# A change to a kernel

A Trainium2 kernel in raw Bass. Each change is traced through the code before it is run; then its result is given, and at the end why.

## The inputs

From the reference program:

~~~python
D_MODEL = 1024
BATCH = 1
SEQ = 256
DEPTH = 2
DEC_BATCH = 8
DEC_SEQ = 4
PAST_LEN = 2048
PAGE_SIZE = 128
N_A_LAYERS = DEPTH // 2
N_B_LAYERS = DEPTH - N_A_LAYERS
N_DENSE = (DEPTH + 1) // 2
N_MOE = DEPTH // 2
CONV_CH = D_MODEL
CONV_W = 31
HEAD_DIM = 64
N_HEADS = D_MODEL // HEAD_DIM
N_KV_HEADS = 4
GROUP = N_HEADS // N_KV_HEADS
WINDOW = 128
BLOCK = WINDOW
NUM_BUCKETS = 32
MAX_DISTANCE = 128
D_FF = 2816
N_EXPERTS = 8
TOP_K = 2
D_FF_EXPERT = 3584
EPS = 1e-6
kernel_name = 'yoco_conformer_swa_sink_moe_step'
_drawn_inputs = setup_inputs
def setup_inputs(seed: int = 0) -> dict:
    key = jax.random.key(seed)
    ks = iter(jax.random.split(key, 40))
    def nrm(shape, scale):
        return jax.random.normal(next(ks), shape, jnp.float32) * scale
    def gain(shape):
        return 1.0 + nrm(shape, 0.02)
    HD = N_HEADS * HEAD_DIM
    return {
        'x_prompt': nrm((BATCH, SEQ, D_MODEL), 1.0),
        'x_sample': nrm((DEC_BATCH, DEC_SEQ, D_MODEL), 1.0),
        'state_conv': nrm((N_A_LAYERS, DEC_BATCH, CONV_W - 1, CONV_CH), 0.5),
        'cache_k_win': nrm((DEC_BATCH, WINDOW, N_KV_HEADS, HEAD_DIM), 1.0),
        'cache_v_win': nrm((DEC_BATCH, WINDOW, N_KV_HEADS, HEAD_DIM), 1.0),
        'g_conv_norm': gain((N_A_LAYERS, D_MODEL)),
        'w_pw1': nrm((N_A_LAYERS, D_MODEL, 2 * CONV_CH), D_MODEL ** -0.5),
        'b_pw1': nrm((N_A_LAYERS, 2 * CONV_CH), 0.02),
        'w_dw': nrm((N_A_LAYERS, CONV_W, CONV_CH), CONV_W ** -0.5),
        'b_dw': nrm((N_A_LAYERS, CONV_CH), 0.02),
        'g_ln': gain((N_A_LAYERS, CONV_CH)),
        'b_ln': nrm((N_A_LAYERS, CONV_CH), 0.02),
        'w_pw2': nrm((N_A_LAYERS, CONV_CH, D_MODEL), CONV_CH ** -0.5),
        'b_pw2': nrm((N_A_LAYERS, D_MODEL), 0.02),
        'g_kv_norm': gain((D_MODEL,)),
        'w_kv': nrm((D_MODEL, 2 * N_KV_HEADS * HEAD_DIM), D_MODEL ** -0.5),
        'g_k_norm': gain((HEAD_DIM,)),
        'g_attn_norm': gain((N_B_LAYERS, D_MODEL)),
        'w_q': nrm((N_B_LAYERS, D_MODEL, HD), D_MODEL ** -0.5),
        'g_q_norm': gain((N_B_LAYERS, HEAD_DIM)),
        'sinks': nrm((N_B_LAYERS, N_HEADS), 1.0),
        'w_o': nrm((N_B_LAYERS, HD, D_MODEL), HD ** -0.5),
        'rel_bias': nrm((NUM_BUCKETS, N_HEADS), 0.5),
        'g_ffn_norm': gain((N_DENSE, D_MODEL)),
        'w_gate': nrm((N_DENSE, D_MODEL, D_FF), D_MODEL ** -0.5),
        'w_up': nrm((N_DENSE, D_MODEL, D_FF), D_MODEL ** -0.5),
        'w_down': nrm((N_DENSE, D_FF, D_MODEL), D_FF ** -0.5),
        'g_moe_norm': gain((N_MOE, D_MODEL)),
        'w_router': nrm((N_MOE, D_MODEL, N_EXPERTS), D_MODEL ** -0.5),
        'w_e_gate': nrm((N_MOE, N_EXPERTS, D_MODEL, D_FF_EXPERT), D_MODEL ** -0.5),
        'w_e_up': nrm((N_MOE, N_EXPERTS, D_MODEL, D_FF_EXPERT), D_MODEL ** -0.5),
        'w_e_down': nrm((N_MOE, N_EXPERTS, D_FF_EXPERT, D_MODEL), D_FF_EXPERT ** -0.5),
    }
def setup_inputs(seed=0):
    import zlib
    import numpy as np
    out = dict(_drawn_inputs(seed))
    spreads = {}
    factors = {'g_kv_norm': 8.09,
     'g_attn_norm': 27.073,
     'g_q_norm': 35.761,
     'sinks': 18.446,
     'g_ffn_norm': 3.633,
     'b_ln': 2.754,
     'g_moe_norm': 8.0}
    for name, (base, spread) in spreads.items():
        noise = np.random.default_rng([zlib.crc32(name.encode()), seed]).standard_normal(out[name].shape)
        drawn = base * np.exp(spread * noise) if base else spread * noise
        out[name] = __import__('jax').numpy.asarray(drawn.astype(out[name].dtype))
    for name, factor in factors.items():
        out[name] = (out[name] * factor).astype(out[name].dtype)
    return out
~~~

## The kernel

This version passes the check below. Parts that the changes do not touch are left out, as marked.

~~~python
from contextlib import ExitStack
import numpy as np
import concourse.bass as bass
from concourse import mybir
F32 = mybir.dt.float32
F32R = mybir.dt.float32r
I32 = mybir.dt.int32
ALU = mybir.AluOpType
ACT = mybir.ActivationFunctionType
AX = mybir.AxisListType
P = 128
D = 1024
KT_D = D // P
SEQ, NB, DS = 256, 8, 4
NS = NB * DS
T = SEQ + NS
TT = [(0, 128), (128, 128), (256, NS)]
CW = 31
HD, NH, NKV, GR = 64, 16, 4, 4
WIN = 128
FF, FE, NE, TOP_K = 2816, 3584, 8, 2
# ... lines 22 to 27 left out
CH = 256
NCH = FE // CH
# ... lines 30 to 32 left out
SLOTS = 128
PASSES = -(-T // SLOTS)
GATES_AT = KT_D + 2
# ... lines 36 to 72 left out
def build(nc, io):
    with ExitStack() as ctx:
        def sb(name, shape, dt=F32, stack=ctx):
            return stack.enter_context(nc.sbuf_tensor(name, shape, dt))
        def sem(name):
            return ctx.enter_context(nc.semaphore(name))
        bank = [ctx.enter_context(nc.psum_tensor(f"bank{i}", [P, 512], F32)) for i in range(8)]
        STAT, MEAN = bank[7], bank[6]
# ... lines 81 to 83 left out
        X = sb("X", [P, KT_D, T])
# ... lines 85 to 93 left out
        def phase(*tensors):
            phases[0] += 1
            with ExitStack() as stack:
                return [sb(f"{n}_{phases[0]}", s, dt, stack) for n, s, dt in tensors]
# ... lines 98 to 111 left out
        _, _, Q, K, V, KC, VC, small, G_hi, G_lo = phase(
            *attn, ("G_hi", [P, KT_D, T], F32R), ("G_lo", [P, KT_D, T], F32R))
        bias, S, pT, SS, bias_o = phase(
# ... lines 115 to 118 left out
        bias_c = raw_flat[:, 1024:1024 + WIN]
        bias_n = small[:, 0, 28:28 + DS]
        r_tok = small[:, 1, 28:31]
        pTc = sq[:].rearrange("p a t -> p (a t)")[:, 0:512]
# ... lines 123 to 138 stand in the diff
            return vec[:, a:a + n]
        def c(name):
            return con[:, CON[name][0]:CON[name][1]]
        ident = c("ident")
        router = vec[:, VEC["router"][0]:VEC["router"][1]].rearrange("p (k e) -> p k e", k=KT_D)
        landed = [sem(f"landed{i}") for i in range(LAND)]
        hi_done = sem("hi_done")
        split = sem("split")
        used = sem("used")
        d_hi_done = sem("d_hi_done")
        d_split = sem("d_split")
        d_used = sem("d_used")
        in_vec, in_con, in_rel, in_state = (sem(n) for n in ("in_vec", "in_con", "in_rel", "in_state"))
        in_x = [sem(f"in_x{i}") for i in range(4)]
        sq_ready, sq_summed, sd_ready, rr_ready = (sem(n) for n in
                                                   ("sq_ready", "sq_summed", "sd_ready", "rr_ready"))
        raw_ready, h_hi_ready = sem("raw_ready"), sem("h_hi_ready")
        h_ready = [sem("h_ready_even"), sem("h_ready_odd")]
        dve_seq = sem("dve_seq")
        rel_sum, rb_ready, rb_stored = sem("rel_sum"), sem("rb_ready"), sem("rb_stored")
        sig_ready, u_ready = sem("sig_ready"), sem("u_ready")
        diag_ready, diag_used, cv_done, cp_ready = (sem(n) for n in ("diag_ready", "diag_used", "cv_done", "cp_ready"))
        in_dw, cs_ready, cg_ready = (sem(n) for n in ("in_dw", "cs_ready", "cg_ready"))
        tap_ready, tap_added = sem("tap_ready"), sem("tap_added")
        win_ready, c_ready, mean_ready, xc_ready, ln_ready = (
            sem(n) for n in ("win_ready", "c_ready", "mean_ready", "xc_ready", "ln_ready"))
        pw2_done, x_conv = sem("pw2_done"), sem("x_conv")
        g_scaled, silu_ready, a_raw, a_hi_ready, a_ready = (
            sem(n) for n in ("g_scaled", "silu_ready", "a_raw", "a_hi_ready", "a_ready"))
        down_done, x_ffn = sem("down_done"), sem("x_ffn")
        kq_done, kq_sq, kq_ms, kq_sd, kq_ready = (
            sem(n) for n in ("kq_done", "kq_sq", "kq_ms", "kq_sd", "kq_ready"))
        v_done, v_ready, in_kc, in_vc = sem("v_done"), sem("v_ready"), sem("in_kc"), sem("in_vc")
        in_bias = [sem("in_bias0"), sem("in_bias1")]
        sc_done, s_ready, nm_ready, es_arg, p_ready, pn_ready = (
            sem(n) for n in ("sc_done", "s_ready", "nm_ready", "es_arg", "p_ready", "pn_ready"))
        pT_done, pT_ready, pv_done, o_hi_ready, o_ready = (
            sem(n) for n in ("pT_done", "pT_ready", "pv_done", "o_hi_ready", "o_ready"))
        kq_copied = sem("kq_copied")
        qz_zero, kq_scaled, rt_done, rt_ready = (sem(n) for n in ("qz_zero", "kq_scaled", "rt_done", "rt_ready"))
        qz_ready, kc_ready, in_bias_s = sem("qz_ready"), sem("kc_ready"), sem("in_bias_s")
        wo_done, x_attn = sem("wo_done"), sem("x_attn")
# ... lines 181 to 187 stand in the diff
            sem(n) for n in ("esilu_ready", "he_ready", "heT_done", "heT_hi_ready", "heT_ready"))
        oe_ready, y_done, y_added = (
            sem(n) for n in ("oe_ready", "y_done", "y_added"))
        stored, conv_stored, kv_stored = sem("stored"), sem("conv_stored"), sem("kv_stored")
# ... lines 192 to 196 left out
        OUT_STEPS = [i for i, _step in enumerate(STEPS) if _step is None or _step[0] % 2 == 1]
# ... lines 198 to 202 left out
        def h_number(a, k):
            return KT_D * a + k if a < 3 else 3 * KT_D + 2 * k + (a - 3)
        def toeplitz(head, n_heads, rows, first, cols):
# ... lines 206 to 211 stand in the diff
            for i in range(4):
                sp.dma_start(X[:, 2 * i:2 * i + 2, :], io["x"][:, 2 * i:2 * i + 2, :]).then_inc(in_x[i], 16)
            for n in range(DENSE):
# ... lines 215 to 220 left out
            def expert_pass(first_trip):
                with sp.Fori(0, NE) as e:
# ... lines 223 to 240 left out
            n_trips = sp.value_load(trips[0:1, 1:2], min_val=NE, max_val=PASSES * NE)
            for half in range(2):
                sp.wait_ge(y_added, n_trips * KT_D + 4 * (half + 1))
                sp.dma_start(io["y"][:, 4 * half:4 * half + 4, :], X[:, 4 * half:4 * half + 4, :]).then_inc(stored, 16)
# ... lines 245 to 248 left out
        def _(pe):
# ... lines 250 to 284 left out
            for m, j in enumerate(range(DVE_CONV, KT_D)):
# ... lines 286 to 297 left out
                pe.sem_inc(cv_done, 1)
# ... lines 299 to 395 left out
            for t in range(KT_D):
# ... lines 397 to 407 left out
                if t % 2:
                    pe.wait_ge(kq_done, 2 + t + 1)
                    pe.sem_inc(used, 1)
# ... lines 411 to 444 left out
            def attend(s):
                pe.wait_ge(pn_ready, s + 1)
                for m in range(TURNS[s], TURNS[s + 1]):
# ... lines 448 to 450 left out
                    for g in range(GR):
                        out = bank[4 + m % 2][:, P * g:P * g + P]
                        if STEPS[s] is None:
                            src = SS[:, g, 0:WIN] if kb == 0 else SS[:, g, WIN:WIN + NS]
# ... lines 455 to 489 left out
                    scores(s + 2)
                attend(s)
            def route_sums(k):
# ... lines 493 to 500 stand in the diff
                last.then_inc(sq_summed, 1)
                for i, (t0, nt) in enumerate(TT):
# ... lines 503 to 509 stand in the diff
                for i, (t0, nt) in enumerate(TT):
                    last = pe.transpose(bank[4 + i][0:nt, P * (k % 4):P * (k % 4) + P], Hm[:, k, t0:t0 + nt], ident)
                if k % 4 == 3:
                    last.then_inc(htok_done, 1)
            pe.wait_ge(o_ready, len(OUT_STEPS))
            for d in range(KT_D):
# ... lines 516 to 522 left out
                if d % 2:
                    pe.wait_ge(wo_done, d + 1)
                    pe.sem_inc(used, 1)
# ... lines 526 to 529 left out
            pe.sem_inc(d_used, 2)
# ... lines 531 to 534 left out
            sel = lg[:, 1]
            pe.wait_ge(sel_ready, 1)
            for i, (t0, nt) in enumerate(TT):
                for j in range(i + 1):
                    m = TT[j][1]
                    pe.matmul(STAT[0:nt, 32 + NE * i:32 + NE * i + NE], (c("before") if j == i else c("ones"))[0:m, 0:nt],
                              sel[0:m, j, :], start=(j == 0), stop=(j == i))
            for j in range(3):
# ... lines 543 to 563 stand in the diff
                pe.wait_ge(oe_ready, trip * 2 + 2)
# ... lines 565 to 571 stand in the diff
                    pe.wait_ge(split, trip * (2 * NCH) + n + 1)
                    for k in range(4):
                        kk = 4 * h + k
                        last = mm3(bank[ch % 2][:, :], (xe_hi[:, kk * P:kk * P + P], xe_lo[:, kk * P:kk * P + P]),
# ... lines 576 to 578 left out
                def turn(ch):
                    pe.wait_ge(he_ready, trip * NCH + ch + 1)
                    for k in range(2):
                        last = pe.transpose(bank[6][:, P * k:P * k + P], he[:, P * k:P * k + P], ident)
                    last.then_inc(heT_done, 1)
                def down(ch):
                    pe.wait_ge(heT_ready, trip * NCH + ch + 1)
                    if ch == 0:
                        pe.wait_ge(oe_ready, trip * 2 + 2)
                    pe.wait_ge(d_split, trip * NCH + ch + 1 + 2)
                    for h in range(2):
                        for k in range(2):
                            a = D * k + 512 * h
                            last = mm3(bank[2 + h][:, :], (heT_hi[:, P * k:P * k + P], heT_lo[:, P * k:P * k + P]),
                                       (d_hi[ch % 2][:, a:a + 512], d_lo[ch % 2][:, a:a + 512]),
                                       ch == 0 and k == 0, ch == NCH - 1 and k == 1)
                    last.then_inc(d_used, 1)
# ... lines 596 to 599 left out
                for ch in range(NCH):
                    if ch + 1 < NCH:
                        gate_up(ch + 1, 0)
                        turn(ch)
# ... lines 604 to 621 stand in the diff
        def _(act):
            act.dma_start(con[:], io["con"]).then_inc(in_con, 16)
            act.dma_start(vec[:], io["vec"]).then_inc(in_vec, 16)
            n_hi = 0
            def hi_to(m):
                nonlocal n_hi
                while n_hi < min(m, DENSE):
# ... lines 629 to 633 left out
                    act.copy(w_hi[n % RING][:, 0:cols], land[n % LAND][:, 0:cols]).then_inc(hi_done, 1)
                    n_hi += 1
            def square(q, src, k):
                if KT_D * q + k >= 2:
                    act.wait_ge(sq_summed, KT_D * q + k - 1)
                act.activation(sq[:, k % 2, :], src[:, k, :], ACT.Square).then_inc(sq_ready, 1)
            def root(q):
                act.wait_ge(sq_summed, KT_D * (q + 1))
                act.activation(sd[:], STAT[:, 0:T], ACT.Sqrt, bias=c("eps")).then_inc(sd_ready, 1)
            def h_hi(a, k, dst):
                m = h_number(a, k)
                act.wait_ge(raw_ready, m + 1)
                act.copy(dst[:, k, :], raw[:, m % RAW, :]).then_inc(h_hi_ready, 1)
# ... lines 647 to 655 left out
            def tap(w):
                act.wait_ge(u_ready, 1)
                x, scale = Up[:, 0, w:w + SEQ], w_dw[:, 0, w:w + 1]
                if w == 0:
                    act.activation(C[:, 0, 0:SEQ], x, ACT.Identity, scale=scale, bias=v("b_dw", 0)).then_inc(tap_ready, 1)
                else:
                    if w > 4:
                        act.wait_ge(tap_added, w - 4)
                    act.activation(prod[:, w % 4, :], x, ACT.Identity, scale=scale).then_inc(tap_ready, 1)
# ... lines 665 to 704 left out
            for half in range(2):
                for i in range(FH):
# ... lines 707 to 713 left out
                    act.copy(A_hi[:, f % (FH + 1), :], raw[:, f % RAW, :]).then_inc(a_hi_ready, 1)
# ... lines 715 to 730 left out
            def head_square(i):
                src = K[:, i, :] if i < 2 else Q[:, i - 2, :]
# ... lines 733 to 751 left out
            act.copy(r_tok[0:NS, 2:3], bank[6][0:NS, 2:3]).then_inc(rt_ready, 1)
# ... lines 753 to 799 left out
            for s in range(len(STEPS)):
# ... lines 801 to 806 left out
                for m in range(TURNS[s], TURNS[s + 1]):
# ... lines 808 to 810 left out
                    if STEPS[s] is not None:
                        act.copy(pT[:, m % 2, :], bank[4 + m % 2][:, :]).then_inc(pT_ready, 1)
                    elif m == TURNS[s]:
                        act.copy(pTc, bank[4 + m % 2][:, :]).then_inc(pT_ready, 1)
                    else:
                        act.copy(pTn, bank[4 + m % 2][0:NS, :]).then_inc(pT_ready, 1)
                if s == 0:
                    act.wait_ge(kq_ready, 2 + KT_D)
                    per_head = P * RLEN
                    for two in range(2):
                        for dst, first, cols in ((bias_c, P - 1, WIN), (bias_n, 2 * P - 1, DS)):
                            act.dma_start(dst[64 * two:64 * two + 64, :],
                                          bass.AP(tensor=io["rel_rows"].tensor, offset=first,
                                                  ap=[[per_head, NH], [RLEN - 1, DS], [1, cols]])).then_inc(in_bias_s, 16)
            o_hi(len(STEPS) - 1)
            def expert_hi(trip, ch, j):
                u = 3 * ch + j
                act.wait_ge(landed[(DENSE + u) % LAND], trip * (16 * UPE // LAND) + 16 * ((DENSE + u) // LAND + 1))
                if j < 2:
                    n = DENSE + 2 * ch + j
                    act.wait_ge(used, trip * (2 * NCH) + n - RING + 1)
                    act.copy(w_hi[n % RING][:], land[(DENSE + u) % LAND][:]).then_inc(hi_done, 1)
                else:
                    act.wait_ge(d_used, trip * NCH + ch + 1)
                    act.copy(d_hi[ch % 2][:], land[(DENSE + u) % LAND][:]).then_inc(d_hi_done, 1)
            def h_tok(h):
# ... lines 837 to 844 stand in the diff
                if k % 2 and k < KT_D - 1:
                    expert_hi(0, *FIRST_UNITS[k // 2])
                if k == 5:
                    h_tok(0)
            act.wait_ge(lg_done, 1)
            act.activation(rt[:], STAT[:, 0:3], ACT.Sqrt, bias=c("eps")).then_inc(sd_ready, 1)
# ... lines 851 to 856 stand in the diff
            act.wait_ge(route_ready, 1)
            n_trips = act.value_load(trips[0:1, 1:2], min_val=NE, max_val=PASSES * NE)
            def xe_split(first, h):
                act.wait_ge(gathered, first + h + 1)
                act.copy(xe_hi[:, 512 * h:512 * h + 512], bank[4 + h][:, :]).then_inc(xe_hi_ready, 1)
            xe_split(0, 0)
            xe_split(0, 1)
            with act.Fori(0, n_trips) as trip:
                for ch in range(NCH):
                    act.wait_ge(used, trip * (2 * NCH) + DENSE + 2 * ch + 2)
                    act.activation(silu_g[:], bank[ch % 2][:, 0:CH], ACT.Silu).then_inc(esilu_ready, 1)
                    if ch == GATES_AT + 1:
                        act.wait_ge(PT_done, trip + 1)
                        act.copy(PT[:, :], bank[7][:, 0:T]).then_inc(PT_ready, 1)
# ... lines 871 to 876 left out
                    act.wait_ge(d_used, trip * NCH + ch + 2)
                    act.copy(heT_hi[:], bank[6][:, 0:CH]).then_inc(heT_hi_ready, 1)
# ... lines 879 to 881 left out
                    elif ch + 2 == NCH:
                        with act.If(trip < n_trips - 1):
                            expert_hi(trip, ch + 2, 0)
                            expert_hi(trip, ch + 2, 1)
                    else:
                        with act.If(trip < n_trips - 1):
                            xe_split((trip + 1) * 2, 1)
                            expert_hi(trip, ch + 2, 0)
# ... lines 890 to 896 stand in the diff
        def _(dve):
            count = [0]
            def seq(ins):
                count[0] += 1
                ins.then_inc(dve_seq, 1)
                dve.wait_ge(dve_seq, count[0])
            n_lo = 0
            def lo_to(m):
                nonlocal n_lo
                while n_lo < min(m, DENSE):
# ... lines 907 to 909 left out
                    dve.tensor_tensor(w_lo[n % RING][:, 0:cols], land[n % LAND][:, 0:cols],
                                      w_hi[n % RING][:, 0:cols].bitcast(F32), ALU.subtract).then_inc(split, 1)
                    n_lo += 1
            def inverse_root(q):
                dve.wait_ge(sd_ready, q + 1)
                dve.reciprocal(rr[:], sd[:]).then_inc(rr_ready, 1)
                dve.wait_ge(rr_ready, q + 1)
            def h_lo_odd(a, k, hi, lo):
                m = h_number(a, k)
                dve.wait_ge(h_hi_ready, m + 1)
                dve.tensor_tensor(lo[:, k, :], raw[:, m % RAW, :], hi[:, k, :].bitcast(F32),
                                  ALU.subtract).then_inc(h_ready[1], 1)
            def gained(a, gain, k):
                m = h_number(a, k)
                dve.wait_ge(h_ready[m % 2], m // 2 - 1)
                dve.tensor_scalar(raw[:, m % RAW, :], X[:, k, :], v(gain, k), None, ALU.mult).then_inc(raw_ready, 1)
# ... lines 926 to 930 left out
            for k in range(KT_D):
# ... lines 932 to 934 left out
                dve.scalar_tensor_tensor(out=raw[:, m % RAW, :], in0=X[:, k, :], scalar=v("g_conv", k), in1=rr[:],
                                         op0=ALU.mult, op1=ALU.mult).then_inc(raw_ready, 1)
# ... lines 937 to 941 left out
            def tap(j, w):
# ... lines 943 to 951 left out
                else:
                    dve.wait_ge(dve_seq, tap_done[w % 2])
                    ins = dve.scalar_tensor_tensor(out=acc, in0=x, scalar=w_dw[:, j, w:w + 1], in1=acc,
# ... lines 955 to 958 left out
                if w == CW - 1:
                    dve.wait_ge(dve_seq, count[0])
                    dve.tensor_tensor(C[:, j, 0:SEQ], C[:, j, 0:SEQ], odd[:], ALU.add).then_inc(c_ready, 1)
            def sample_conv(j):
# ... lines 963 to 965 left out
                dve.tensor_scalar(out, out, v("b_dw", j), None, ALU.add).then_inc(cs_ready, 1)
# ... lines 967 to 969 left out
            for j in range(KT_D):
# ... lines 971 to 977 left out
                dve.scalar_tensor_tensor(out=Up[:, j, CW - 1:CW - 1 + SEQ], in0=bank[2 * (j % 2)][:, 0:SEQ],
                                         scalar=v("b_a", j), in1=gate_s[:, j % 2, 0:SEQ],
                                         op0=ALU.add, op1=ALU.mult).then_inc(u_ready, 1)
# ... lines 981 to 1075 left out
            def soft_args(s):
                sm = small[:, s % 2, :]
                dve.wait_ge(sc_done, s + 1)
                if STEPS[s] is None:
# ... lines 1080 to 1082 left out
                    for h in range(2):
                        src = bank[2 * (s % 2) + h][:, 0:2 * (WIN + NS)].rearrange("p (a s) -> p a s", a=2)
# ... lines 1085 to 1092 left out
                    dve.tensor_scalar(sm[:, 4:8], sm[:, 0:4], -1.0, None, ALU.mult).then_inc(nm_ready, 1)
                    dve.wait_ge(nm_ready, s + 1)
                    dve.tensor_scalar(sm[:, 12:16], sm[:, 4:8], v("sink_row"), None, ALU.add).then_inc(es_arg, 1)
# ... lines 1096 to 1112 left out
                dve.tensor_scalar(sm[:, 4:8], sm[:, 0:4], -1.0, None, ALU.mult).then_inc(nm_ready, 1)
                dve.tensor_tensor(sm[:, 12:16], v("sinks", GR * n, GR), sm[:, 0:4],
                                  ALU.subtract).then_inc(es_arg, 1)
# ... lines 1116 to 1155 left out
            o_lo(len(STEPS) - 1)
            def expert_lo(trip, ch, j):
                n, slot = DENSE + 2 * ch + j, (DENSE + 3 * ch + j) % LAND
                dve.wait_ge(hi_done, trip * (2 * NCH) + n + 1)
# ... lines 1160 to 1167 stand in the diff
                dve.wait_ge(x_attn, d + 1)
                dve.tensor_scalar(Hm[:, d, :], X[:, d, :], v("g_moe", d), None, ALU.mult).then_inc(hm_ready, 1)
                if d % 2 and d < KT_D - 1:
# ... lines 1171 to 1177 stand in the diff
            seq(dve.tensor_reduce(top[:, 0:3], LG, AX.X, ALU.max))
            dve.tensor_tensor(DIFF, LG, top[:, 0:3].unsqueeze(2).to_broadcast([P, 3, NE]),
                              ALU.subtract).then_inc(lg_ready, 1)
            other = LG.unsqueeze(2).to_broadcast([P, 3, NE, NE])
            mine = LG.unsqueeze(3).to_broadcast([P, 3, NE, NE])
            tie = c("tie").rearrange("p (e f) -> p e f", e=NE).unsqueeze(1).to_broadcast([P, 3, NE, NE])
            dve.tensor_tensor(cmp_[:, 0], other, mine, ALU.is_gt)
            seq(dve.tensor_tensor(cmp_[:, 1], other, mine, ALU.is_equal))
            seq(dve.tensor_tensor(cmp_[:, 1], cmp_[:, 1], tie, ALU.mult))
            seq(dve.tensor_tensor(cmp_[:, 0], cmp_[:, 0], cmp_[:, 1], ALU.add))
            seq(dve.tensor_reduce(TMP, cmp_[:, 0], AX.X, ALU.add))
# ... lines 1189 to 1191 left out
            seq(dve.tensor_tensor(EX, EX, SEL, ALU.mult))
            seq(dve.tensor_reduce(top[:, 4:7], EX, AX.X, ALU.add))
            seq(dve.reciprocal(top[:, 4:7], top[:, 4:7]))
            seq(dve.tensor_tensor(COMB, EX, top[:, 4:7].unsqueeze(2).to_broadcast([P, 3, NE]), ALU.mult))
            seq(dve.tensor_scalar(TMP, SEL, -NOT_HERE, NOT_HERE, ALU.mult, ALU.add))
            dve.wait_ge(pos_done, 1)
            dve.tensor_tensor(TMP[:, 0:2, :], TMP[:, 0:2, :], STAT[:, 32:32 + 2 * NE].rearrange("p (i e) -> p i e", i=2), ALU.add)
            seq(dve.tensor_tensor(TMP[0:NS, 2, :], TMP[0:NS, 2, :], STAT[0:NS, 32 + 2 * NE:32 + 3 * NE], ALU.add))
            for p in range(PASSES):
                dve.tensor_copy(gate_of[:, :, NE * p:NE * p + NE], COMB)
# ... lines 1202 to 1216 stand in the diff
            seq(dve.tensor_tensor(top[:, 11:12], top[:, 9:10], top[:, 10:11], ALU.add))
            seq(dve.tensor_scalar(top[:, 12:13], top[:, 11:12], float(NE), None, ALU.mult))
            dve.tensor_copy(trips[0:1, 0:2], top[0:1, 11:13]).then_inc(route_ready, 1)
            dve.wait_ge(route_ready, 1)
            n_trips = dve.value_load(trips[0:1, 1:2], min_val=NE, max_val=PASSES * NE)
            def xe_rest(first, h):
                dve.wait_ge(xe_hi_ready, first + h + 1)
                dve.tensor_tensor(xe_lo[:, 512 * h:512 * h + 512], bank[4 + h][:, :],
                                  xe_hi[:, 512 * h:512 * h + 512].bitcast(F32), ALU.subtract).then_inc(xe_ready, 1)
            def add_back(trip, k, src=bank[7]):
                dve.wait_ge(y_done, trip * KT_D + k + 1)
                dve.tensor_tensor(X[:, k, :], src[:, 0:T], X[:, k, :], ALU.add).then_inc(y_added, 1)
# ... lines 1229 to 1231 left out
            with dve.Fori(0, n_trips) as trip:
                for ch in range(NCH):
                    dve.wait_ge(esilu_ready, trip * NCH + ch + 1)
                    dve.tensor_tensor(he[:], silu_g[:], bank[ch % 2][:, CH:2 * CH], ALU.mult).then_inc(he_ready, 1)
# ... lines 1236 to 1243 left out
                    dve.tensor_tensor(heT_lo[:], bank[6][:, 0:CH], heT_hi[:].bitcast(F32),
                                      ALU.subtract).then_inc(heT_ready, 1)
# ... lines 1246 to 1248 left out
                    elif ch + 2 == NCH:
                        with dve.If(trip < n_trips - 1):
                            expert_lo(trip, ch + 2, 0)
                            expert_lo(trip, ch + 2, 1)
                    else:
                        with dve.If(trip < n_trips - 1):
                            xe_rest((trip + 1) * 2, 1)
                            expert_lo(trip, ch + 2, 0)
# ... lines 1257 to 1264 stand in the diff
        def _(pool):
            def h_lo_even(a, tiles, hi, lo):
                for k in tiles:
                    pool.wait_ge(h_hi_ready, h_number(a, k) + 1)
                    pool.tensor_tensor(lo[:, k, :], raw[:, h_number(a, k) % RAW, :], hi[:, k, :].bitcast(F32),
                                       ALU.subtract).then_inc(h_ready[0], 1)
            def diagonals(m):
                for g, taps in enumerate(GROUPS):
                    if m >= 1:
                        pool.wait_ge(diag_used, len(GROUPS) * (m - 1) + g + 1)
                    pool.tensor_tensor(diag[:, g, 0:len(taps), :],
                                       ident.unsqueeze(1).to_broadcast([P, len(taps), P]),
                                       w_dw[:, DVE_CONV + m, taps[0]:taps[-1] + 1].unsqueeze(2).to_broadcast(
                                           [P, len(taps), P]), ALU.mult).then_inc(diag_ready, 1)
# ... lines 1279 to 1287 left out
            def add_tap(w):
# ... lines 1289 to 1292 left out
                pool.tensor_tensor(out, out, prod[:, w % 4, :], ALU.add).then_inc(cg_ready if w == CW - 1 else tap_added, 1)
            for j in range(KT_D):
# ... lines 1295 to 1300 left out
                pool.tensor_tensor(win[:], windows, w_dw[:, j, :].unsqueeze(1).unsqueeze(1).to_broadcast(
                    [P, NB, DS, CW]), ALU.mult).then_inc(win_ready, 1)
# ... lines 1303 to 1316 left out
            for f in range(FT):
                pool.wait_ge(a_hi_ready, f + 1)
                pool.tensor_tensor(A_lo[:, f % (FH + 1), :], raw[:, f % RAW, :],
                                   A_hi[:, f % (FH + 1), :].bitcast(F32), ALU.subtract).then_inc(a_ready, 1)
# ... lines 1321 to 1323 left out
            for i in range(2 + KT_D):
                dst = K[:, i, :] if i < 2 else Q[:, i - 2, :]
                pool.wait_ge(kq_copied, i + 1)
                pool.tensor_tensor(dst, dst, rr[:], ALU.mult).then_inc(kq_scaled, 1)
# ... lines 1328 to 1342 left out
            pool.dma_start(bass.AP(tensor=io["v_s"].tensor, offset=(WIN - DS) * 256,
                                   ap=[[WIN * 256, NB], [256, DS], [1, 256]]), V[0:NS, 2, :]).then_inc(kv_stored, 16)
            def expert_lo(trip, ch):
                slot = (DENSE + 3 * ch + 2) % LAND
# ... lines 1347 to 1353 stand in the diff
            n_trips = pool.value_load(trips[0:1, 1:2], min_val=NE, max_val=PASSES * NE)
            with pool.Fori(0, n_trips) as trip:
                for ch in range(NCH):
# ... lines 1357 to 1362 stand in the diff
    n = np.maximum(dist, 0)
    exact = 16
    large = exact + (np.log(np.maximum(n, 1) / exact) / np.log(128 / exact) * (32 - exact)).astype(np.int32)
    return np.where(n < exact, n, np.minimum(large, 31)).astype(np.int32)
def _constants():
# ... lines 1368 to 1372 left out
    put("ident", np.eye(P))
    put("mean_d", 1.0 / D)
# ... lines 1375 to 1394 left out
    ch = lambda a: a.reshape(KT_D, P).T
# ... lines 1396 to 1466 left out
~~~

## The check

Each version is built for the chip and then run in the instruction-level simulator with its race detector on. The run must end, and the outputs must be finite and agree with the reference within bounds. A version can fail by a data race, a semaphore race, a deadlock, NaN or inf, wrong values, a read of memory that it has not written, or a refusal by the build. The simulator fills memory that was never written with NaN and refuses most reads of bytes that still belong to an earlier tile.

## Change 1, to the kernel above

~~~diff
--- before.py
+++ after.py
@@ -123,16 +123,17 @@
         pTn = stats[:].rearrange("p a t -> p (a t)")[0:NS, 0:512]
         moe = [("d_hi0", [P, UNIT], F32R), ("d_hi1", [P, UNIT], F32R),
                ("d_lo0", [P, UNIT], F32R), ("d_lo1", [P, UNIT], F32R),
-               ("H_tok", [P, 3, D], F32), ("pick", [P, 3, SLOTS], F32), ("PG", [P, 3, SLOTS], F32),
-               ("PT", [SLOTS, T], F32), ("slot_of", [P, 3, PASSES * NE + 1], F32),
+               ("oe_hi", [SLOTS, D], F32R), ("oe_lo", [SLOTS, D], F32R), ("pick", [P, 3, SLOTS], F32),
+               ("PT", [SLOTS, T], F32R), ("tok", [P, 3, 2], F32), ("slot_row", [SLOTS, 1], I32),
+               ("slot_gate", [SLOTS, 1], F32), ("slot_of", [P, 3, PASSES * NE + 1], F32),
                ("gate_of", [P, 3, PASSES * NE + 1], F32), ("lg", [P, 6, 3, NE], F32), ("rt", [P, 3], F32),
                ("cmp", [P, 2, 3, NE, NE], F32), ("top", [P, 16], F32), ("trips", [1, 2], I32)]
-        (d_hi0, d_hi1, d_lo0, d_lo1, H_tok, pick, PG, PT, slot_of, gate_of, lg, rt, cmp_, top, trips,
-         xe_hi, xe_lo, silu_g, he, heT_hi, heT_lo, oe) = phase(
-            *moe, ("xe_hi", [P, D], F32R), ("xe_lo", [P, D], F32R), ("silu_g", [P, CH], F32),
-            ("he", [SLOTS, CH], F32), ("heT_hi", [P, CH], F32R), ("heT_lo", [P, CH], F32R),
-            ("oe", [SLOTS, D], F32))
-        Hm = phase(*moe, ("Hm", [P, KT_D, T], F32))[-1]
+        (d_hi0, d_hi1, d_lo0, d_lo1, oe_hi, oe_lo, pick, PT, tok, slot_row, slot_gate, slot_of, gate_of, lg, rt,
+         cmp_, top, trips, xe_hi, xe_lo, xt, silu_g, he, heT_hi, heT_lo) = phase(
+            *moe, ("xe_hi", [P, D], F32R), ("xe_lo", [P, D], F32R), ("xt", [SLOTS, D], F32),
+            ("silu_g", [P, CH], F32), ("he", [SLOTS, CH], F32), ("heT_hi", [P, CH], F32R), ("heT_lo", [P, CH], F32R))
+        Hm, H_tok, zero_row = phase(*moe, ("Hm", [P, KT_D, T], F32), ("H_tok", [P, 3, D], F32),
+                                    ("zero_row", [1, D], F32))[-3:]
         d_hi, d_lo = [d_hi0, d_hi1], [d_lo0, d_lo1]
         def v(name, k=0, n=1):
             a = VEC[name][0] + k
@@ -181,7 +182,10 @@
         hm_ready, lg_done, lg_ready, htok_done, htok_ready, ex_ready, sel_ready, pos_done, route_ready = (
             sem(n) for n in ("hm_ready", "lg_done", "lg_ready", "htok_done", "htok_ready", "ex_ready",
                              "sel_ready", "pos_done", "route_ready"))
-        PG_ready = sem("PG_ready")
+        h_stored, rt_inverse, htok_scaled, rows_placed, rows_ready, gates_ready, xt_ready, oe_hi_ready, zero_made, pick_zero, zero_stored = (
+            sem(n) for n in ("h_stored", "rt_inverse", "htok_scaled", "rows_placed", "rows_ready", "gates_ready",
+                             "xt_ready", "oe_hi_ready", "zero_made", "pick_zero",
+                             "zero_stored"))
         P_ready, gathered, xe_hi_ready, xe_ready, PT_done, PT_ready = (
             sem(n) for n in ("P_ready", "gathered", "xe_hi_ready", "xe_ready", "PT_done", "PT_ready"))
         esilu_ready, he_ready, heT_done, heT_hi_ready, heT_ready = (
@@ -206,6 +210,7 @@
             per_head = P * RLEN
             return bass.AP(tensor=io["rel_rows"].tensor, offset=head * per_head + first,
                            ap=[[RLEN - 1, rows], [per_head, n_heads], [1, cols]])
+        h_rows = nc.dram_tensor("h_rows", [T + 1, D], F32, kind="Internal").ap()
         block = ctx.enter_context(nc.Block())
         @block.sync
         def _(sp):
@@ -493,8 +498,8 @@
                 pe.wait_ge(sq_ready, KT_D * 4 + k + 1)
                 pe.wait_ge(hm_ready, k + 1)
                 if k == 0:
-                    pe.wait_ge(PT_ready, 1)
-                    pe.matmul(STAT[:, 0:32], ident, PT[:, 0:32], start=True, stop=False)
+                    pe.wait_ge(pick_zero, 1)
+                    pe.matmul(STAT[:, 0:32], ident, pick[:, 0, 0:32], start=True, stop=False)
                 for i, (t0, nt) in enumerate(TT):
                     last = pe.matmul(STAT[0:nt, i:i + 1], sq[:, k % 2, t0:t0 + nt], c("mean_d")[:, 0:1],
                                      start=False, stop=False)
@@ -503,7 +508,7 @@
                     last = pe.matmul(STAT[0:nt, 8 + NE * i:8 + NE * i + NE], Hm[:, k, t0:t0 + nt], router[:, k, :],
                                      start=False, stop=False)
                 if k == KT_D - 1:
-                    pe.matmul(STAT[:, 0:32], ident, PT[:, 0:32], start=False, stop=True).then_inc(lg_done, 1)
+                    pe.matmul(STAT[:, 0:32], ident, pick[:, 0, 0:32], start=False, stop=True).then_inc(lg_done, 1)
             def to_tokens(k):
                 if k >= 4:
                     pe.wait_ge(htok_ready, 3)
@@ -543,21 +548,24 @@
                 m = TT[j][1]
                 last = pe.matmul(STAT[:, 64:64 + NE], c("ones")[0:m, :], sel[0:m, j, :], start=(j == 0), stop=(j == 2))
             last.then_inc(pos_done, 1)
-            def gather(h):
+            def gather(trip, h):
+                pe.wait_ge(xt_ready, 16 * (trip + 1))
                 for k in range(4):
-                    for j, (t0, nt) in enumerate(TT):
-                        last = pe.matmul(bank[4 + h][:, P * k:P * k + P],
-                                         H_tok[0:nt, j, (4 * h + k) * P:(4 * h + k + 1) * P],
-                                         pick[0:nt, j, :], start=(j == 0), stop=(j == 2))
+                    last = pe.transpose(bank[4 + h][:, P * k:P * k + P], xt[:, (4 * h + k) * P:(4 * h + k + 1) * P], ident)
                 last.then_inc(gathered, 1)
-            def turn_gates():
+            def slot_rows(out):
                 for j, (t0, nt) in enumerate(TT):
-                    last = pe.transpose(bank[7][:, t0:t0 + nt], PG[0:nt, j, :], ident[0:nt, 0:nt])
+                    last = pe.matmul(out[:, 0:2], pick[0:nt, j, :], tok[0:nt, j, :], start=(j == 0), stop=(j == 2))
+                last.then_inc(rows_placed, 1)
+            def turn_picks():
+                for j, (t0, nt) in enumerate(TT):
+                    last = pe.transpose(bank[7][:, t0:t0 + nt], pick[0:nt, j, :], ident[0:nt, 0:nt])
                 last.then_inc(PT_done, 1)
+            pe.wait_ge(P_ready, 1)
+            slot_rows(bank[6])
             pe.wait_ge(htok_ready, 6)
-            pe.wait_ge(P_ready, 1)
-            gather(0)
-            gather(1)
+            gather(0, 0)
+            gather(0, 1)
             pe.wait_ge(route_ready, 1)
             n_trips = pe.value_load(trips[0:1, 1:2], min_val=NE, max_val=PASSES * NE)
             def back(trip, k, out=bank[7], banks=1):
@@ -565,7 +573,10 @@
                 pe.wait_ge(PT_ready, trip + 1)
                 if k >= banks:
                     pe.wait_ge(y_added, trip * KT_D + (k - banks + 1))
-                pe.matmul(out[:, 0:T], oe[:, P * k:P * k + P], PT[:, :], start=True, stop=True).then_inc(y_done, 1)
+                if banks == 1 and k == 0:
+                    pe.wait_ge(gates_ready, trip + 1)
+                pe.matmul(out[:, 0:T], oe_hi[:, P * k:P * k + P], PT[:, :], start=True, stop=False)
+                pe.matmul(out[:, 0:T], oe_lo[:, P * k:P * k + P], PT[:, :], start=False, stop=True).then_inc(y_done, 1)
             with pe.Fori(0, n_trips) as trip:
                 def gate_up(ch, h):
                     n = DENSE + 2 * ch + h
@@ -604,18 +615,21 @@
                         gate_up(ch + 1, 1)
                     else:
                         with pe.If(trip < n_trips - 1):
-                            pe.wait_ge(P_ready, trip + 2)
-                            gather(0)
+                            gather(trip + 1, 0)
                         turn(ch)
                         with pe.If(trip < n_trips - 1):
-                            gather(1)
+                            gather(trip + 1, 1)
                     down(ch)
                     if 1 <= ch <= KT_D:
                         back(trip, ch - 1)
                     if ch == GATES_AT:
-                        pe.wait_ge(PG_ready, trip + 1)
                         pe.wait_ge(y_added, trip * KT_D + KT_D)
-                        turn_gates()
+                        turn_picks()
+                    if ch == GATES_AT + 1:
+                        with pe.If(trip < n_trips - 1):
+                            pe.wait_ge(P_ready, trip + 2)
+                            pe.wait_ge(PT_ready, trip + 2)
+                            slot_rows(bank[7])
             for k in range(KT_D):
                 back(n_trips, k, bank[4 + k % 4], 4)
         @block.scalar
@@ -837,8 +851,14 @@
                 if h == 0:
                     act.wait_ge(kv_stored, 80)
                 act.wait_ge(htok_done, h + 1)
+                if h == 1:
+                    act.wait_ge(rt_inverse, 1)
                 for i, (t0, nt) in enumerate(TT):
-                    act.copy(H_tok[0:nt, i, 512 * h:512 * h + 512], bank[4 + i][0:nt, :]).then_inc(htok_ready, 1)
+                    if h == 0:
+                        act.copy(H_tok[0:nt, i, 0:512], bank[4 + i][0:nt, :]).then_inc(htok_ready, 1)
+                    else:
+                        act.activation(H_tok[0:nt, i, 512:1024], bank[4 + i][0:nt, :], ACT.Identity,
+                                       scale=rt[0:nt, i:i + 1]).then_inc(htok_ready, 1)
             for k in range(KT_D):
                 act.wait_ge(x_attn, k + 1)
                 square(4, X, k)
@@ -851,6 +871,10 @@
             act.wait_ge(lg_ready, 1)
             act.activation(lg[:, 2], lg[:, 3], ACT.Exp).then_inc(ex_ready, 1)
             h_tok(1)
+            act.wait_ge(htok_scaled, 3)
+            act.wait_ge(htok_ready, 6)
+            for i, (t0, nt) in enumerate(TT):
+                act.dma_start(h_rows[t0:t0 + nt, :], H_tok[0:nt, i, :]).then_inc(h_stored, 16)
             expert_hi(0, *FIRST_UNITS[3])
             expert_hi(0, 0, 2)
             expert_hi(0, 1, 2)
@@ -890,7 +914,10 @@
                             expert_hi(trip, NCH, 2)
                             expert_hi(trip, ch + 2, 1)
                 act.wait_ge(d_used, trip * NCH + NCH + 2)
-                act.copy(oe[:, 0:512], bank[2][:, :]).then_inc(oe_ready, 1)
+                act.wait_ge(gates_ready, trip + 1)
+                for h in range(2):
+                    act.activation(oe_hi[:, 512 * h:512 * h + 512], bank[2 + h][:, :], ACT.Identity,
+                                   scale=slot_gate[:, 0:1]).then_inc(oe_hi_ready, 1)
                 with act.If(trip < n_trips - 1):
                     expert_hi(trip, NCH + 1, 2)
         @block.vector
@@ -1160,8 +1187,14 @@
                 dve.tensor_tensor(w_lo[n % RING][:], land[slot][:], w_hi[n % RING][:].bitcast(F32),
                                   ALU.subtract).then_inc(split, 1)
             dve.wait_ge(kv_stored, 80)
-            dve.memset(oe[:], 0.0).then_inc(oe_ready, 2)
-            dve.memset(PT[:], 0.0).then_inc(PT_ready, 1)
+            dve.memset(oe_hi[:].bitcast(F32), 0.0).then_inc(oe_ready, 1)
+            dve.memset(oe_lo[:].bitcast(F32), 0.0).then_inc(oe_ready, 1)
+            dve.memset(pick[:], 0.0).then_inc(pick_zero, 1)
+            dve.memset(PT[:].bitcast(F32), 0.0).then_inc(PT_ready, 1)
+            dve.memset(zero_row[:], 0.0).then_inc(zero_made, 1)
+            seq(dve.tensor_reduce(top[:, 13:14], c("before"), AX.X, ALU.add))
+            for i, (t0, nt) in enumerate(TT):
+                dve.tensor_scalar(tok[:, i, 0:1], top[:, 13:14], float(T - t0 - (P - 1)), None, ALU.add)
             for d in range(KT_D):
                 dve.wait_ge(wo_done, d + 1)
                 dve.tensor_tensor(X[:, d, :], bank[d % 4][:, 0:T], X[:, d, :], ALU.add).then_inc(x_attn, 1)
@@ -1171,7 +1204,8 @@
                     expert_lo(0, *FIRST_UNITS[d // 2])
             LG, SEL, EX, DIFF, TMP, COMB = (lg[:, i] for i in range(6))
             dve.wait_ge(sd_ready, 5)
-            seq(dve.reciprocal(rt[:], rt[:]))
+            dve.reciprocal(rt[:], rt[:]).then_inc(rt_inverse, 1)
+            dve.wait_ge(rt_inverse, 1)
             dve.wait_ge(lg_done, 1)
             seq(dve.tensor_tensor(LG, STAT[:, 8:8 + 3 * NE].rearrange("p (i e) -> p i e", i=3),
                                   rt[:].unsqueeze(2).to_broadcast([P, 3, NE]), ALU.mult))
@@ -1202,15 +1236,17 @@
                 last = dve.tensor_scalar(slot_of[:, :, NE * p:NE * p + NE], TMP, -float(SLOTS * p), None, ALU.add)
             seq(last)
             def place(t):
+                dve.tensor_copy(tok[:, :, 1:2], gate_of[:, :, bass.ds(t, 1)])
                 for i, (t0, nt) in enumerate(TT):
                     last = dve.tensor_scalar(pick[0:nt, i, :], c("iota")[0:nt, :], slot_of[0:nt, i, bass.ds(t, 1)],
-                                             rt[0:nt, i:i + 1], ALU.is_equal, ALU.mult)
+                                             None, ALU.is_equal)
                 last.then_inc(P_ready, 1)
-                for i, (t0, nt) in enumerate(TT):
-                    last = dve.tensor_scalar(PG[0:nt, i, :], c("iota")[0:nt, :], slot_of[0:nt, i, bass.ds(t, 1)],
-                                             gate_of[0:nt, i, bass.ds(t, 1)], ALU.is_equal, ALU.mult)
-                last.then_inc(PG_ready, 1)
+            def slot_row_of(n, src):
+                dve.wait_ge(rows_placed, n)
+                dve.tensor_scalar(slot_row[:], src[:, 0:1], -1.0, float(T), ALU.mult, ALU.add).then_inc(rows_ready, 1)
             place(0)
+            slot_row_of(1, bank[6])
+            dve.tensor_copy(slot_gate[:], bank[6][:, 1:2]).then_inc(gates_ready, 1)
             seq(dve.tensor_reduce(top[:, 8:9], STAT[:, 64:64 + NE], AX.X, ALU.max))
             seq(dve.tensor_scalar(top[:, 9:10], top[:, 8:9], SLOTS + 0.5, 1.0, ALU.is_gt, ALU.add))
             seq(dve.tensor_scalar(top[:, 10:11], top[:, 8:9], 2 * SLOTS + 0.5, None, ALU.is_gt))
@@ -1257,8 +1293,17 @@
                             expert_lo(trip, ch + 2, 1)
                     if 1 <= ch <= KT_D:
                         add_back(trip, ch - 1)
-                dve.wait_ge(d_used, trip * NCH + NCH + 2)
-                dve.tensor_copy(oe[:, 512:1024], bank[3][:, :]).then_inc(oe_ready, 1)
+                    if ch == GATES_AT + 2:
+                        with dve.If(trip < n_trips - 1):
+                            slot_row_of(trip + 2, bank[7])
+                for h in range(2):
+                    dve.wait_ge(oe_hi_ready, trip * 2 + h + 1)
+                    dve.scalar_tensor_tensor(out=oe_lo[:, 512 * h:512 * h + 512], in0=bank[2 + h][:, :],
+                                             scalar=slot_gate[:, 0:1], in1=oe_hi[:, 512 * h:512 * h + 512].bitcast(F32),
+                                             op0=ALU.mult, op1=ALU.subtract).then_inc(oe_ready, 1)
+                with dve.If(trip < n_trips - 1):
+                    dve.wait_ge(oe_ready, trip * 2 + 4)
+                    dve.tensor_copy(slot_gate[:], bank[7][:, 1:2]).then_inc(gates_ready, 1)
             for k in range(KT_D):
                 add_back(n_trips, k, bank[4 + k % 4])
         @block.gpsimd
@@ -1347,7 +1392,21 @@
                 pool.wait_ge(d_hi_done, trip * NCH + ch + 1)
                 pool.tensor_tensor(d_lo[ch % 2][:], land[slot][:], d_hi[ch % 2][:].bitcast(F32),
                                    ALU.subtract).then_inc(d_split, 1)
+            def gather_rows(trip):
+                pool.wait_ge(rows_ready, trip + 1)
+                pool.indirect_dma_start(xt[:], None, h_rows[:, :],
+                                        bass.IndirectOffsetOnAxis(ap=slot_row[:, 0:1], axis=0)).then_inc(xt_ready, 16)
             pool.sem_inc(d_split, 2)
+            pool.wait_ge(zero_made, 1)
+            pool.dma_start(h_rows[T:T + 1, :], zero_row[:]).then_inc(zero_stored, 16)
+            pool.wait_ge(rt_inverse, 1)
+            for i, (t0, nt) in enumerate(TT):
+                pool.wait_ge(htok_ready, i + 1)
+                pool.tensor_scalar(H_tok[0:nt, i, 0:512], H_tok[0:nt, i, 0:512], rt[0:nt, i:i + 1], None,
+                                   ALU.mult).then_inc(htok_scaled, 1)
+            pool.wait_ge(h_stored, 48)
+            pool.wait_ge(zero_stored, 16)
+            gather_rows(0)
             expert_lo(0, 0)
             expert_lo(0, 1)
             pool.wait_ge(route_ready, 1)
@@ -1357,6 +1416,7 @@
                     if 2 <= ch + 1 < NCH:
                         expert_lo(trip, ch + 1)
                 with pool.If(trip < n_trips - 1):
+                    gather_rows(trip + 1)
                     expert_lo(trip, NCH)
                     expert_lo(trip, NCH + 1)
 def _t5_bucket(dist):
~~~

### Trace

**Step 1. The hunks, in order.**
- Allocation: H_tok and PG leave `moe`. oe_hi, oe_lo, tok, slot_row and slot_gate enter, PT becomes F32R, xt joins the trip phase, and H_tok and zero_row follow Hm.
- Semaphores: PG_ready goes; h_stored, rt_inverse, htok_scaled, rows_placed, rows_ready, gates_ready, xt_ready, oe_hi_ready, zero_made, pick_zero and zero_stored arrive.
- DRAM tensor h_rows [289, 1024].
- PE: the STAT zero operand becomes pick; gather becomes transposes of xt into banks 4 and 5; `slot_rows` writes bank 6, later bank 7; `turn_picks` writes bank 7; back uses oe_hi and oe_lo.
- ACT: the second half of H_tok is scaled by rt, three stores go to h_rows, and oe_hi is scaled by slot_gate.
- DVE: new memsets, the tok column, place, slot_row, slot_gate and oe_lo.
- Pool: the zero row store, scaling of the first half of H_tok, and the indirect gather into xt.

**Step 2. Are the row numbers right?** `top[:, 13:14]` sums `before`, which from its use as a prefix count holds 127-p in row p. tok is then 288 - t0 - p, and slot_row = 288 - tok = t0 + p. An empty slot sums to 0 and gives row 288, the zero row, inside T+1 = 289 rows. The constant itself is in left-out lines, but its use by pos_done agrees with this reading.

**Step 3. Is h_rows complete before the gather reads it?** Pool scales tile i after `htok_ready, i + 1`. ACT waits `htok_scaled, 3` and `htok_ready, 6`, then issues three stores of 16 each. Pool waits `h_stored, 48` and `zero_stored, 16` before `gather_rows(0)`. The Trainium skill's DMA page says the full completion count is what shows the data has landed, and each of these waits takes the full count. That also frees H_tok before xt is written over part of it.

**Step 4. Overlay of the phases.** Without padding, Hm takes 9216 bytes after `moe` and H_tok the next 12288. xt takes bytes 8192 to 12288 of the same area, so it overlaps the end of Hm and the start of H_tok. The Hm reads end before htok_done 2, which precedes the stores awaited in step 3. zero_row begins 21504 bytes in; whether its memset meets an earlier attention tensor depends on left-out sizes and is not decided here.

**Step 5. First trip set-up on PE, bank 6.** The old order was `pe.wait_ge(htok_ready, 6)`, `pe.wait_ge(P_ready, 1)`, then gather into banks 4 and 5. The new order is `pe.wait_ge(P_ready, 1)`, `slot_rows(bank[6])`, then `pe.wait_ge(htok_ready, 6)`.

`to_tokens(k)` for k = 4..7 put the second half of the tokens in banks 4, 5 and 6; tile 2 is in `bank[6][0:32, 0:512]`. ACT reads it in `h_tok(1)`: `act.activation(H_tok[0:nt, i, 512:1024], bank[4 + i][0:nt, :], ...)`, and the i = 2 read is what raises htok_ready to 6. slot_rows writes `bank[6][:, 0:2]`, which includes partitions 0..31 of columns 0 and 1.

Does P_ready 1 imply that the ACT read is over? P_ready comes from `place(0)` on DVE. The printed chain behind it is sd_ready 5, rt_inverse, lg_done, the compares, the masked exponent (ex_ready), pos_done, and the slot_of writes.

On ACT the exponent that increments ex_ready is issued before `h_tok(1)`. A wait on ex_ready therefore covers nothing in h_tok(1). pos_done comes from PE, whose sums wait for `sel_ready, 1` from DVE. The only earlier PE wait of this kind is `htok_ready, 3` in to_tokens, which covers the first half alone. rt_inverse runs from DVE to ACT and gives no edge back. Lines 531 to 534 and 1189 to 1191 are left out; no printed line puts a wait for htok_ready 6 ahead of slot_rows.

The ACT read of bank 6 and the PE write of bank 6 are thus unordered. They share bytes as well as bank and quadrant. If ACT is late, columns 512 and 513 of the tokens in tile 2 are replaced. The Trainium skill's PSUM page says that a TensorE write and a ScalarE read of one bank and quadrant at once are a collision, and that the hardware does not arbitrate.

**Step 6. Does the wait after slot_rows help?** `pe.wait_ge(htok_ready, 6)` stands behind the write on the same queue. It guards gather(0, 0) and gather(0, 1) in banks 4 and 5, but not bank 6.

**Step 7. Later use of bank 6.** DVE reads columns 0 and 1 for slot_row and slot_gate after rows_placed 1. The first `turn(0)` rewrites bank 6 after he_ready 1, which DVE raises later in its own stream. That side holds.

**Step 8. Bank 7 in the loop.** With GATES_AT = 10, turn_picks writes at ch 10 after all y_added of the trip. ACT copies at ch 11 and raises PT_ready to trip + 2 (the memset gave 1). slot_rows(bank[7]) at ch 11 waits for that and for P_ready trip + 2. DVE reads the row column at ch 12 and the gate column at the end of the trip. The next write, back(trip+1, 0), waits `gates_ready, trip + 2`. On the last trip the If skips the pair, and the final backs use banks 4 to 7 with no gates wait; the last gate copy came from the trip before and precedes the last trip's oe work.

**Step 9. slot_gate, oe and xt.** oe_ready is 2 from the two memsets and gains 2 a trip. In trip 0, DVE waits 4 before rewriting slot_gate, and ACT's reads are covered by oe_hi_ready. For xt, gather_rows(1) needs rows_ready 2, hence rows_placed 2, which PE reaches only after its transposes of xt for trip 0. Matmuls complete in program order, so the reads are over.

**Step 10. Legality and cycles.** Pool touches only SBUF and DRAM. slot_rows needs two columns, and DVE has one PSUM tensor input in the oe_lo instruction. ACT waits for htok_scaled 3, whose Pool chain needs only rt_inverse and htok_ready 3, already produced, so no cycle appears.

**Step 11. Weighing.** The main finding is step 5: the first slot_rows write is put ahead of the wait that protected banks 4 to 6. On usual timing ACT finishes early, so values might come out right, but the race detector should see two unordered accesses. The undecided zero_row overlay would be of the same kind. The forecast is a data race on bank 6 between ACT's h_tok(1) and PE's slot_rows.

Verdict before the run: it fails with a data race (chance of passing: 15 in 100).

### Result

The version failed with a data race.

~~~text
PsumBankConflict: PSUM bank conflict (core 0): PE WRITE(bank6) and the earlier Activation READ(bank6) both use PSUM bank 6, partitions 0-31, and nothing orders them: the earlier instruction is Activation instruction #359 and engine PE is only synchronized with Activation instructions through #356.
Prior Instruction I-6404 : ACT Activation out=[dt.float32@H_tok_6_set+2560:[[3072, 32], [1, 512]]] in=[dt.float32@bank6_set:[[512, 32], [1, 512]], 0, dt.float32@rt_5_set+2:[[3, 32], [1, 1]], 0] func=ActivationFunctionType.Identity  update:S[htok_ready]++1
Current Instruction I-4658 :  PE Matmult wait:S[P_ready]>=1 out=[dt.float32@bank6_set:[[512, 128], [1, 2]]] in=[dt.float32@tok_5_set:[[6, 128], [1, 2]], dt.float32@pick_5_set:[[384, 128], [1, 128]]] start_tensor_calc=True stop_tensor_calc=False tile_size=(128, 128) tile_position=(0, 0) 
~~~

## Trying a fix

Step 5 found this fault. The message's PE WRITE(bank6) is the `slot_rows(bank[6])` matmul, which waits only for P_ready. Its Activation READ(bank6), #359, is the i = 2 read of `h_tok(1)`, and PE is synchronized only through #356. The write needs htok_ready 6 before it.

~~~diff
--- before.py
+++ after.py
@@ -562,7 +562,7 @@
                     last = pe.transpose(bank[7][:, t0:t0 + nt], pick[0:nt, j, :], ident[0:nt, 0:nt])
                 last.then_inc(PT_done, 1)
+            pe.wait_ge(htok_ready, 6)
             pe.wait_ge(P_ready, 1)
             slot_rows(bank[6])
-            pe.wait_ge(htok_ready, 6)
             gather(0, 0)
             gather(0, 1)
~~~

The i = 2 read raises htok_ready to 6, so every ACT read of banks 4 to 6 precedes the first `slot_rows` write. No count changes. A cycle is unlikely: `h_tok(1)` needs rt_inverse and htok_done 2, and neither depends on slot_rows. The main risk is a second fault further on, in the loop's bank 7 hand-overs, the indirect gather or the left-out placement lines, none of which the failing run had confirmed. Chance of passing: 80 in 100.

The patched version passed the check.

The run confirms that the early write was the fault; the patched version was not run on a chip. The patch cures it: `htok_ready, 6` comes with the last token read of bank 6. It gives up the overlap of the first `slot_rows` with `h_tok(1)`; a bank without a pending reader would keep it. The phrase "every ACT read of banks 4 to 6" in the text before the run does not hold for the reads after `h_tok(1)`: `act.copy(heT_hi[:], bank[6][:, 0:CH])` comes later.

## Why change 1 failed

The rule is that a PSUM write must be ordered behind every earlier read or write of its bank and quadrant by another engine. Before the change, `gather` stood behind both PE waits and nothing there wrote bank 6. A chip could be harmed: the Trainium skill's PSUM page says such an overlap raises PSUM_COLLISION, and the read mostly returns wrong data. Whether the two meet in time there is not run.

The trace in hindsight. The forecast was right, and step 5 decided it.

Two phrases are false. Step 5 counts ex_ready in the printed chain, but DVE's wait on ex_ready is not printed; the conclusion stands. Step 10 says the Pool chain "needs only rt_inverse and htok_ready 3"; Pool first waits `pool.wait_ge(zero_made, 1)`. DVE raises that before rt_inverse, so the absence of a cycle stands.

Recounted and sound: 288 - t0 - p, 9216, 12288, 8192 to 12288, 21504, 16 by 3 = 48, GATES_AT = 10, and oe_ready 4 in trip 0.

Step 4's zero_row overlay rested on left-out sizes; the patched version keeps it and passes, so the checker sees no fault there. The reading of `before` in step 2 was inferred from its use and is borne out by the same pass.

To carry over. When a new PSUM write is placed ahead of an existing wait, list the last readers and writers of that bank on every other engine and check that the write's own waits cover them. A wait later on the same queue protects nothing before it.
